# A change to a kernel

A Trainium2 kernel in raw Bass. Each change is traced through the code before it is run; then its result is given, and at the end why.

## The inputs

From the reference program:

~~~python
D_MODEL = 1024
BATCH = 1
SEQ = 1024
DEPTH = 1
D_MIX = 2 * D_MODEL
ATTN_WIDTH = D_MIX // 2
V_HEAD_DIM = 128
QK_HEAD_DIM = V_HEAD_DIM // 2
ATTN_HEADS = ATTN_WIDTH // V_HEAD_DIM
Q_WIDTH = ATTN_HEADS * 2 * QK_HEAD_DIM
K_WIDTH = ATTN_HEADS * 2 * QK_HEAD_DIM
V_WIDTH = ATTN_HEADS * V_HEAD_DIM
LRU_WIDTH = D_MIX - ATTN_WIDTH
LRU_BLOCKS = 8
LRU_BLOCK = LRU_WIDTH // LRU_BLOCKS
LRU_C = 8.0
CONV_WIDTH = 4
Q_BLOCK = 128
NORM_EPS = 1e-6
IN_SPLITS = (Q_WIDTH, K_WIDTH, V_WIDTH, ATTN_WIDTH, LRU_WIDTH, LRU_WIDTH)
D_IN_PROJ = sum(IN_SPLITS)
SPLIT_POINTS = tuple(int(v) for v in np.cumsum(IN_SPLITS)[:-1])
SSD_D_INNER = 1024
SSD_HEAD_DIM = 64
SSD_HEADS = SSD_D_INNER // SSD_HEAD_DIM
SSD_GROUPS = 2
SSD_STATE = 128
SSD_CONV = 4
SSD_CHUNK = 128
SSD_CONV_DIM = SSD_D_INNER + 2 * SSD_GROUPS * SSD_STATE
ATTN_HEAD_DIM = 128
ATTN_HEADS_PER_GROUP = 4
DILATED_GROUPS = ((128, 1), (512, 4), (2048, 16))
ATTN_WIDTH_2 = ATTN_HEADS_2 * ATTN_HEAD_DIM
EPS = 1e-6
def setup_inputs(seed=0):
    out = dict(first_inputs(seed))
    for name, value in second_inputs(seed + 1).items():
        if name != "x":
            out[name + "_2"] = value
    return out
def setup_inputs(seed=0):
    import zlib
    import numpy as np
    out = dict(_drawn_inputs(seed))
    spreads = {}
    factors = {'lambda_q1': 3.446,
     'lambda_q2': 8.0,
     'b_rgate': 8.0,
     'b_igate': 8.0,
     'b_ada_2': 3.487,
     'conv_b_2': 8.0,
     'd_skip_2': 8.0,
     'ssd_norm_w_2': 5.191,
     'q_norm_w_2': 8.0,
     'k_norm_w_2': 8.0,
     'pool_scale_2': 4.861}
    for name, (base, spread) in spreads.items():
        noise = np.random.default_rng([zlib.crc32(name.encode()), seed]).standard_normal(out[name].shape)
        drawn = base * np.exp(spread * noise) if base else spread * noise
        out[name] = __import__('jax').numpy.asarray(drawn.astype(out[name].dtype))
    for name, factor in factors.items():
        out[name] = (out[name] * factor).astype(out[name].dtype)
    return out
~~~

## The kernel

This version passes the check below. Parts that the changes do not touch are left out, as marked.

~~~python
import math
from contextlib import ExitStack
import concourse.bass as bass
import numpy as np
from concourse import mybir
F32 = mybir.dt.float32
F32R = mybir.dt.float32r
BF16 = mybir.dt.bfloat16
ALU = mybir.AluOpType
ACT = mybir.ActivationFunctionType
AX = mybir.AxisListType.X
ds = bass.ds
P = 128
D = 1024
T = 1024
KT = D // P
TT = T // P
HALF = 512
HEADS = 8
# ... lines 20 to 29 left out
ATT_SLABS = 4 * HEADS
# ... lines 31 to 33 left out
OUT1_0 = ATT_0 + ATT_SLABS
DT_0 = OUT1_0 + OUT1_SLABS
# ... lines 36 to 41 left out
DL_ROUNDS = 4
# ... lines 43 to 56 left out
    at = 0
# ... lines 58 to 70 left out
        self.sem, self.base, self.off, self.var, self.per = sem, 0, 0, None, 0
# ... lines 72 to 87 left out
def make_core(nc, ctx):
# ... lines 89 to 92 left out
    def at(name, kb, shape, dt=F32):
        size = 4 * int(np.prod(shape[1:]))
        assert kb * 1024 + size <= k.top, (name, kb, size)
        return nc.alloc_sbuf_tensor_at(name, shape, dt, offset=base + int(kb * 1024))[:]
    def sem(name):
        return ctx.enter_context(nc.semaphore(name))
    k.at, k.sem = at, sem
# ... lines 100 to 107 left out
    k.H, k.Y, k.W = 30, 94, 158
    k.F = k.Y
    k.hhi = at("h_hi", k.H, [P, KT, T], F32R)
    k.hlo = at("h_lo", k.H + 32, [P, KT, T], F32R)
    k.bank = [ctx.enter_context(nc.psum_tensor(f"proj_bank{c}", [P, HALF], F32)) for c in range(2)]
    k.aux = ctx.enter_context(nc.psum_tensor("aux_banks", [P, 6, HALF], F32))
# ... lines 114 to 124 left out
    k.s_hi = sem("slab_hi_made")
    k.s_begun = sem("slab_begun")
    k.s_split = sem("slab_split")
    k.s_proj = sem("chunk_projected")
    k.s_stage = sem("stage_ended")
    k.s_vstep = sem("dve_step")
    k.s_astep = sem("act_step")
    k.vstep, k.astep = Count(k.s_vstep), Count(k.s_astep)
    k.s_sum, k.s_var, k.s_col, k.s_spread = sem("norm_summed"), sem("norm_var"), sem("norm_rstd"), sem("norm_spread")
    k.s_normed, k.s_high, k.s_low = sem("normed"), sem("normed_high"), sem("normed_low")
    k.s_gates, k.s_mixed = sem("branch_gates"), sem("branch_mixed")
    k.s_x = [sem(f"x_loaded_{i}") for i in range(KT // X_TILES)]
    k.norms, k.splits, k.branches = 0, 0, 0
    k.stage = 0
    return k
def param(k, name, i=0, n=1):
    a, _ = PARAM_COLS[name]
    return k.par[:, a + i:a + i + n]
def param_dyn(k, name, i, step=1):
    a, _ = PARAM_COLS[name]
    return k.par[:, ds(i * step + a, 1)]
def begin(k, eng):
    if k.stage:
        eng.wait_ge(k.s_stage, 3 * k.stage)
def end(k, eng):
    eng.drain().then_inc(k.s_stage, 1)
def project(k, pe, slab, slot, chunk, bank, hi, lo, ks=range(KT), first=True, last=True, counts=True, ready=None):
    if chunk == 0:
        pe.wait_ge(k.s_split, slab + 1)
    cols = slice(chunk * HALF, (chunk + 1) * HALF)
    ks = list(ks)
    for a, (wk, xk) in enumerate((i, i) if isinstance(i, int) else i for i in ks):
        if ready is not None and chunk == 0 and (a == 0 or len(ready) == 2):
            pe.wait_ge(ready[0], ready[1] + (xk + 1 if len(ready) == 2 else ready[2]))
        pe.matmul(bank, k.whi[:, slot, wk, :], hi[:, xk, cols], start=first and a == 0, stop=False)
# ... lines 160 to 166 stand in the diff
    def _(pool):
        def one(slab, slot, round_, reuse):
            pool.wait_ge(k.s_raw[slot], (round_ + 1) * 16)
            if reuse:
                pool.wait_ge(k.s_proj, slab * 2 - 2)
            pool.sem_inc(k.s_begun, 1)
            pool.tensor_copy(k.whi[:, slot], k.raw[:, slot]).then_inc(k.s_hi, 1)
            pool.wait_ge(k.s_hi, slab + 1)
            pool.tensor_tensor(k.wlo[:, slot], k.raw[:, slot], k.whi[:, slot].bitcast(F32), ALU.subtract).then_inc(k.s_split, 1)
        one(0, 0, 0, False)
        one(1, 1, 0, False)
        with pool.Fori(1, N_SLABS // 2) as i:
            for s in range(2):
                one(i * 2 + s, s, i, True)
        if N_SLABS % 2:
            one(N_SLABS - 1, 0, N_SLABS // 2, True)
def load_slab(k, sp, wts, slab, slot, reuse):
    if reuse:
        sp.wait_ge(k.s_split, slab - 1)
    src = wts[slab] if isinstance(slab, int) else wts[ds(slab, 1)].rearrange("a p k m -> (a p) k m")
    sp.dma_start(k.raw[:, slot], src).then_inc(k.s_raw[slot], 16)
def softplus_dve(k, dve, act_exp_done, out, e, relu, s, s2, p):
    v = k.vstep
    dve.wait_ge(*act_exp_done)
    v.settle(dve, dve.tensor_scalar(s, e, 2.0, None, ALU.add))
    v.settle(dve, dve.reciprocal(s2, s))
    v.settle(dve, dve.tensor_tensor(s, e, s2, ALU.mult))
    v.settle(dve, dve.tensor_tensor(s2, s, s, ALU.mult))
    v.settle(dve, dve.tensor_scalar(p, s2, 2.0 / 19.0, None, ALU.mult))
    for n in range(17, 1, -2):
        v.settle(dve, dve.scalar_tensor_tensor(p, p, 2.0 / n, s2, ALU.add, ALU.mult))
# ... lines 198 to 230 left out
        mm = pe.matmul(k.aux[0:1, bank0 + c, :], k.ones, sq[:, t % 2, c * HALF:(c + 1) * HALF], start=t == 0, stop=t == KT - 1)
    mm.then_inc(s_used, 1)
def sums_out(k, act, row, bank0, s_used):
    act.wait_ge(s_used, KT)
    act.activation(row, k.aux[0:1, bank0:bank0 + 2, :].rearrange("p a b -> p (a b)"), ACT.Copy)
# ... lines 236 to 263 left out
def norm_split_stage(k, block, src, ssum, gain, shift, tmp):
# ... lines 265 to 272 left out
    def _(dve):
        dve.wait_ge(k.s_spread, spread)
        def low(t):
            dve.wait_ge(k.s_high, done + t + 1)
            hi = k.hhi[:, t, :].bitcast(F32)
            if shift is None:
                ins = dve.tensor_tensor(k.hlo[:, t, :], tmp[:, t % 2], hi, ALU.subtract)
            else:
                ins = dve.scalar_tensor_tensor(k.hlo[:, t, :], tmp[:, t % 2], shift(t), hi, ALU.add, ALU.subtract)
            ins.then_inc(k.s_low, 1)
        for t in range(KT):
# ... lines 284 to 286 left out
            if t >= 1:
                low(t - 1)
        low(KT - 1)
        end(k, dve)
    @block.scalar
    def _(act):
        for t in range(KT):
            act.wait_ge(k.s_normed, done + t + 1)
            if shift is None:
                ins = act.activation(k.hhi[:, t, :], tmp[:, t % 2], ACT.Copy)
# ... lines 297 to 301 left out
def setup_stage(k, block, xT, params, consts, wts):
# ... lines 303 to 305 left out
    k.lamt = k.at("lambda_tmp", k.Y, [P, 8])
    k.one64 = k.at("ones_square", k.Y + 1, [P, P])
# ... lines 308 to 326 left out
def vectors_stage(k, block):
    tmp = k.at("setup_tmp", k.Y + 0.25, [P, 7, 8])
# ... lines 329 to 347 left out
def lru_stage(k, block, wts, gate_w, ada_w):
# ... lines 349 to 354 left out
    k.y = k.at("y", k.Y, [P, 2 * KT, T])
    s_gw, s_ada, s_ada_used = k.sem("gate_w_loaded"), [k.sem(f"ada_loaded_{i}") for i in range(2)], k.sem("ada_used")
    s_evac, s_conv, s_gates, s_sig = k.sem("lru_evacuated"), k.sem("lru_conv_made"), k.sem("lru_gates"), k.sem("lru_sigmoids")
# ... lines 358 to 361 left out
    k.banks_read = (s_evac, 2 * LRU_SLABS + 2)
    EV, AD = 2, 6
    @block.sync
    def _(sp):
        with sp.Fori(0, LRU_BLOCKS) as n:
# ... lines 367 to 372 left out
    def _(pe):
# ... lines 374 to 379 left out
        pe.sem_inc(s_evac, EV)
        with pe.Fori(0, LRU_BLOCKS) as n:
            for s in range(2):
                for c in range(2):
                    pe.wait_ge(s_evac, n * 4 + (2 * s + c + 1))
                    project(k, pe, n * 2 + (LRU_0 + s), s, c, k.bank[c][:], k.hhi, k.hlo, ready=h_ready)
# ... lines 386 to 400 left out
    def _(act):
# ... lines 402 to 404 left out
        act.sem_inc(s_sig, 1)
        flat = k.aux[:].rearrange("p a b -> p (a b)")
        def x_in(n, c):
            act.wait_ge(s_conv, n + 1)
            act.wait_ge(k.s_proj, n * 4 + (2 * LRU_0 + c + 1))
            act.activation(xpad[:, 3 + c * HALF:3 + (c + 1) * HALF], k.bank[c][:], ACT.Copy).then_inc(s_evac, 1)
        def rest(n, last):
            for c in range(2):
                act.wait_ge(k.s_proj, n * 4 + (2 * LRU_0 + 3 + c))
                act.activation(k.y[:, ds(n + KT, 1), c * HALF:(c + 1) * HALF].rearrange("p a b -> p (a b)"),
                               k.bank[c][:], ACT.Silu).then_inc(s_evac, 1)
# ... lines 416 to 422 left out
            if not last:
# ... lines 424 to 426 left out
            if not last:
# ... lines 428 to 430 left out
        with act.Fori(0, LRU_BLOCKS - 1) as n:
# ... lines 432 to 437 left out
    def _(dve):
        begin(k, dve)
        dve.sem_inc(s_ada_used, 2)
        dve.memset(acc[:], 0.0).then_inc(s_ada_used, 1)
        dve.sem_inc(s_conv, 1)
        dve.sem_inc(s_y, 1)
        dve.sem_inc(s_col, 1)
# ... lines 445 to 460 left out
        with dve.Fori(0, LRU_BLOCKS) as n:
            v.enter(n, 7)
            dve.wait_ge(s_evac, n * 4 + (EV + 2))
# ... lines 464 to 481 left out
            v.settle(dve, ins)
            v.settle(dve, dve.tensor_tensor_scan(u[:], a[:], g[:], 0.0, ALU.mult, ALU.add))
            dve.wait_ge(s_evac, n * 4 + (EV + 4))
            yt = k.y[:, ds(n + KT, 1), :].rearrange("p a b -> p (a b)")
            dve.tensor_tensor(yt, u[:], yt, ALU.mult).then_inc(s_y, 1)
        v.leave(LRU_BLOCKS)
        columns(LRU_BLOCKS)
        dve.wait_ge(s_lam, 2)
        v.settle(dve, dve.tensor_scalar(k.lamt[:, 4:5], k.lamt[:, 1:2], -1.0, LAM_INIT, ALU.mult, ALU.add))
        dve.tensor_tensor(k.lam, k.lamt[:, 4:5], k.lamt[:, 0:1], ALU.add)
        end(k, dve)
    k.stage += 1
def attention_stage(k, block):
    qt = k.at("att_q", k.W, [P, 2, T])
    kt = k.at("att_k", k.W + 8, [P, 2, T])
    vtok = k.at("att_v", k.W + 16, [P, 2, TT, P])
    vt = k.at("att_v_features", k.W + 24, [P, T])
    p = k.at("att_p", k.W + 28, [P, 2, T])
    wt = k.at("att_w_turned", k.W + 36, [P, TT, P])
    o = k.at("att_o", k.W + 40, [P, T])
    sq = k.at("att_o_squared", k.W + 44, [P, T])
    nmax, total, inv, lr = (k.small[:, 48 + 4 * i:50 + 4 * i] for i in range(4))
    mx = k.small[:, 64:66]
    score, turn, out = k.aux[:, 0:4, :], k.aux[:, 4, :], k.aux[:, 5, :]
    s_evac = k.sem("att_evacuated")
    s_score = k.sem("att_scored")
    s_nmax = k.sem("att_max")
    s_exp = k.sem("att_exp")
    s_w = k.sem("att_w")
    s_turned, s_turn_free = k.sem("att_turned"), k.sem("att_turn_read")
    s_out, s_out_free = k.sem("att_out"), k.sem("att_out_read")
# ... lines 513 to 518 stand in the diff
    FIRST, EACH = 2, sum(GROUPS) + 5
    def uses(h):
        return FIRST if isinstance(h, int) and h == 0 else h * EACH + (FIRST - 3)
    class Turns:
        def __init__(self, h):
            self.start, self.n = uses(h), 0
        def next(self):
            self.n += 1
            return self.start + self.n
        def done(self):
            return self.start + self.n
    def heads(eng, one):
        one(0, 0, False, True)
        with eng.Fori(0, (HEADS - 2) // 2) as m:
            for b in range(2):
                one(m * 2 + (1 + b), 1 - b, True, True)
        one(HEADS - 1, 1, True, False)
    @block.tensor
    def _(pe):
        pe.wait_ge(*k.banks_read)
        pe.sem_inc(s_evac, 2)
        def half(h, i):
            use = h * 8 + i
            pe.wait_ge(s_evac, use + 1)
            project(k, pe, h * 4 + (ATT_0 + i // 2), (i // 2) % 2, i % 2, k.bank[i % 2][:], k.hhi, k.hlo)
        def scores(h, par, i, step):
            if i == 0:
                pe.wait_ge(s_evac, h * 8 + (2 + 4))
            pe.wait_ge(s_exp, step * 2 + 2)
            keys = (i + 1) * P
            for c in range(2):
                rows = slice(c * QK, (c + 1) * QK)
                q = qt[rows, par, i * P:(i + 1) * P]
                for a in range(0, i * P, HALF):
                    n = min(HALF, i * P - a)
                    pe.matmul(score[:, 2 * c + a // HALF, 0:n], q, kt[rows, par, a:a + n], start=True, stop=True)
                a = (i * P) % HALF
                own = score[:, 2 * c + i * P // HALF, a:a + P]
                pe.matmul(own, q, kt[rows, par, i * P:keys], start=True, stop=False)
                mm = pe.matmul(own, k.mask[:, 0], k.mask[:, 1], start=False, stop=True)
                mm.then_inc(s_score, 1)
        def turn_group(turns, ins):
            pe.wait_ge(s_turn_free, turns.next())
            for a, x in enumerate(ins):
                mm = pe.transpose(turn[:, a * P:(a + 1) * P], x, k.ident)
            mm.then_inc(s_turned, 1)
        def values(turns, h, a):
            pe.wait_ge(s_evac, h * 8 + (2 + 6))
            turn_group(turns, [vt[:, j * P:(j + 1) * P] for j in range(4 * a, 4 * a + 4)])
        def statistics(turns, h):
            pe.wait_ge(s_sq, h + 1)
            pe.wait_ge(s_turn_free, turns.next())
            for j in range(TT):
                mm = pe.matmul(turn[:, j:j + 1], sq[:, j * P:(j + 1) * P], k.ones, start=True, stop=True)
            mm.then_inc(s_turned, 1)
        def spread(turns, h, a):
            pe.wait_ge(s_col, h + 1)
            pe.wait_ge(s_turn_free, turns.next())
            for j in range(4):
# ... lines 578 to 583 stand in the diff
                pe.wait_ge(s_w, h * TT + (i + 1))
                for a in range(0, i + 1, 4):
                    turn_group(turns, [p[:, 0, j * P:(j + 1) * P] for j in range(a, min(a + 4, i + 1))])
                    if a == 0:
                        if i < TT - 1:
                            scores(h, par, i + 1, h * TT + (i + 1))
                        elif more:
                            scores(h + 1, 1 - par, 0, h * TT + TT)
                turned = turns.done()
                if after and i == STATS:
# ... lines 594 to 599 stand in the diff
                    values(turns, h + 1, i - VALUES[0])
                if i % 4 == 0:
                    pe.wait_ge(s_out_free, h * 2 + (i // 4 + 1))
                pe.wait_ge(s_turn_free, turned + 1)
                for j in range(i + 1):
                    mm = pe.matmul(out[:, (i % 4) * P:(i % 4 + 1) * P], vtok[:, par, j, :], wt[:, j, :], start=j == 0, stop=j == i)
                if i % 4 == 3:
                    mm.then_inc(s_out, 1)
        for i in range(8):
            half(0, i)
            if i == 1:
                k.last_sums()
        first = Turns(0)
        first.start = 0
        for a in range(2):
            values(first, 0, a)
        scores(0, 0, 0, 0)
        heads(pe, one)
        last = Turns(HEADS)
        last.start = uses(HEADS) - 2
        statistics(last, HEADS - 1)
        for a in range(2):
            spread(last, HEADS - 1, a)
        end(k, pe)
    @block.scalar
    def _(act):
        begin(k, act)
        act.sem_inc(s_exp, 2)
        act.sem_inc(s_out_free, 1)
        def half(h, par, i):
            act.wait_ge(k.s_proj, h * 8 + (2 * ATT_0 + i + 1))
            cols = slice((i % 2) * HALF, (i % 2 + 1) * HALF)
            bank = k.bank[i % 2][:]
            if i // 2 == 3:
                ins = act.activation(k.y[:, ds(h, 1), cols].rearrange("p a b -> p (a b)"), bank, ACT.Silu)
            else:
                ins = act.activation((qt[:, par, cols], kt[:, par, cols], vt[:, cols])[i // 2], bank, ACT.Copy)
            ins.then_inc(s_evac, 1)
        def softmax(step, i, used):
            keys = (i + 1) * P
            act.wait_ge(s_nmax, step + 1)
            act.wait_ge(s_turned, used)
            flat = score.rearrange("p (c a) b -> p c (a b)", c=2)
            for c in range(2):
                act.activation(p[:, c, 0:keys], flat[:, c, 0:keys], ACT.Exp, bias=nmax[:, c:c + 1], scale=SCALE,
                               accum_out=total[:, c:c + 1]).then_inc(s_exp, 1)
        def square(h):
            act.wait_ge(s_out_free, h * 2 + 3)
            act.activation(sq[:], o[:], ACT.Square).then_inc(s_sq, 1)
# ... lines 649 to 656 stand in the diff
                    softmax(h * TT + (i + 1), i + 1, used)
                elif more:
# ... lines 659 to 664 stand in the diff
                        act.wait_ge(s_y, h + 1)
                    act.activation(o[:, (i // 4) * HALF:(i // 4 + 1) * HALF], out, ACT.Copy).then_inc(s_out_free, 1)
                if after and i == STATS:
                    root(h - 1)
                    used = used + 1
                if after and i in SPREADS:
                    used = used + 1
                if more and i in VALUES:
                    used = used + 1
            square(h)
        for i in range(8):
            half(0, 0, i)
        softmax(0, 0, 2)
        heads(act, one)
        root(HEADS - 1)
        end(k, act)
    @block.vector
    def _(dve):
        begin(k, dve)
        dve.sem_inc(s_turn_free, 1)
        dve.sem_inc(s_y, 1)
        v = k.vstep
        def maxima(step, i):
            keys = (i + 1) * P
            flat = score.rearrange("p (c a) b -> p c (a b)", c=2)
            for c in range(2):
                dve.wait_ge(s_score, step * 2 + (c + 1))
                ins = dve.tensor_reduce(mx[:, c:c + 1], flat[:, c, 0:keys], AX, ALU.max)
            v.settle(dve, ins)
            dve.tensor_scalar(nmax, mx, -SCALE, None, ALU.mult).then_inc(s_nmax, 1)
        def weights(step, i):
            keys = (i + 1) * P
            dve.wait_ge(s_exp, step * 2 + 4)
            v.settle(dve, dve.reciprocal(inv, total))
            v.settle(dve, dve.tensor_scalar(lr[:, 0:1], inv[:, 1:2], k.lam, None, ALU.mult))
            v.settle(dve, dve.tensor_scalar(p[:, 1, 0:keys], p[:, 1, 0:keys], lr[:, 0:1], None, ALU.mult))
            dve.scalar_tensor_tensor(p[:, 0, 0:keys], p[:, 0, 0:keys], inv[:, 0:1], p[:, 1, 0:keys], ALU.mult, ALU.subtract).then_inc(s_w, 1)
        def turned(turns):
            dve.wait_ge(s_turned, turns.next())
        def values(turns, par, a):
            turned(turns)
            dve.tensor_copy(vtok[:, par, 4 * a:4 * a + 4, :].rearrange("p a b -> p (a b)"), turn).then_inc(s_turn_free, 1)
        def statistics(turns, h):
            turned(turns)
            dve.tensor_scalar(k.stat, turn[:, 0:TT], 1.0 / P, EPS, ALU.mult, ALU.add).then_inc(s_turn_free, 1)
            dve.wait_ge(s_turn_free, turns.done() + 1)
            dve.sem_inc(s_var, 1)
        def inverse(h):
            dve.wait_ge(s_root, h + 1)
            dve.reciprocal(k.rstd, k.stat).then_inc(s_col, 1)
        def spread(turns, h, a):
            cols = slice(a * HALF, (a + 1) * HALF)
            yt = k.y[:, ds(h, 1), cols].rearrange("p a b -> p (a b)")
            turned(turns)
            ins = dve.scalar_tensor_tensor(o[:, cols], o[:, cols], k.subg, turn, ALU.mult, ALU.mult)
            ins.then_inc(s_turn_free, 1)
            dve.wait_ge(s_turn_free, turns.done() + 1)
# ... lines 722 to 729 stand in the diff
                for a in range(0, i + 1, 4):
                    n = min(4, i + 1 - a)
                    turned(turns)
                    dve.tensor_copy(wt[:, a:a + n, :].rearrange("p a b -> p (a b)"), turn[:, 0:n * P]).then_inc(s_turn_free, 1)
                    if a == 0 and goes_on:
                        maxima(step, nxt)
                if after and i == STATS:
# ... lines 737 to 742 stand in the diff
                    values(turns, 1 - par, i - VALUES[0])
                if after and i == STATS:
                    inverse(h - 1)
        first = Turns(0)
        first.start = 0
        for a in range(2):
            values(first, 0, a)
        maxima(0, 0)
        weights(0, 0)
        one(0, 0, False, True)
        with dve.Fori(0, (HEADS - 2) // 2) as m:
            v.enter(m, 2 * TT * 4)
            for b in range(2):
                one(m * 2 + (1 + b), 1 - b, True, True)
        v.leave((HEADS - 2) // 2)
        one(HEADS - 1, 1, True, False)
        last = Turns(HEADS)
        last.start = uses(HEADS) - 2
        statistics(last, HEADS - 1)
        inverse(HEADS - 1)
        for a in range(2):
            spread(last, HEADS - 1, a)
# ... lines 765 to 794 stand in the diff
                cols = slice(c * HALF, (c + 1) * HALF)
                act.wait_ge(k.s_proj, f * 4 + (2 * OUT1_0 + 3 + c))
                act.activation(sq[:, cols], k.bank[c][:], ACT.Square)
                act.activation(k.o1[:, ds(f, 1), cols].rearrange("p a b -> p (a b)"), k.bank[c][:], ACT.Copy).then_inc(s_evac, 1)
        end(k, act)
# ... lines 800 to 808 stand in the diff
            dve.wait_ge(s_evac, f * 2 + 4)
            dve.tensor_tensor(k.ssum, k.ssum, sq, ALU.add).then_inc(s_added, 1)
        end(k, dve)
    k.stage += 1
def post_norm_stage(k, block, xT):
    spread, rb = rstd_stage(k, block, k.ssum, D, 0)
    xr = k.at("x_again", k.H, [P, KT, T])
    k.x1 = k.at("x1", k.Y, [P, KT, T])
    tmp = k.at("post_tmp", k.W + 40, [P, 2, T])
    sq = k.at("x1_squared", k.Y + 32, [P, 2, T])
    k.ssum1 = k.at("x1_sum", k.Y + 40, [1, T])
    s_t, s_x1, s_sq, s_add = k.sem("post_normed"), k.sem("x1_made"), k.sem("x1_squares"), k.sem("x1_added")
    @block.tensor
    def _(pe):
        for t in range(KT):
            sum_squares(k, pe, sq, t, 2, s_sq, s_add)
        end(k, pe)
    @block.scalar
    def _(act):
        for i in range(KT // X_TILES):
            act.dma_start(xr[:, i * X_TILES:(i + 1) * X_TILES], xT[i * X_TILES:(i + 1) * X_TILES].rearrange("k p t -> p k t")).then_inc(k.s_x[i], 16)
        for t in range(KT):
            act.wait_ge(s_x1, t + 1)
            act.dma_start(k.x1d[t], k.x1[:, t]).then_inc(k.s_spill, 16)
            if t >= 2:
                act.wait_ge(s_add, t - 1)
            act.activation(sq[:, t % 2], k.x1[:, t], ACT.Square).then_inc(s_sq, 1)
        sums_out(k, act, k.ssum1, 2, s_add)
        end(k, act)
    @block.vector
    def _(dve):
# ... lines 840 to 847 left out
def rest_of_slabs(k, block, wts):
    @block.sync
    def _(sp):
        with sp.Fori(LRU_SLABS // 2 + 1, N_SLABS // 2) as i:
# ... lines 852 to 863 left out
def ssd_norm_stage(k, block):
# ... lines 865 to 868 left out
    GT = KT // 2
    s_var, s_root, s_col, s_b = (k.sem(f"ssd_norm_{n}") for n in ("var", "root", "rstd", "spread"))
    s_h, s_hi, k.s_slo = k.sem("ssd_normed"), k.sem("ssd_high"), k.sem("ssd_low")
# ... lines 872 to 883 left out
    def _(act):
# ... lines 885 to 887 left out
        for t in range(KT):
            act.wait_ge(s_h, t + 1)
            act.activation(k.shi[:, t], tmp[:, t % 2], ACT.Copy).then_inc(s_hi, 1)
        end(k, act)
    @block.vector
    def _(dve):
# ... lines 894 to 897 left out
        def low(t):
            dve.wait_ge(s_hi, t + 1)
            dve.tensor_tensor(k.slo[:, t], tmp[:, t % 2], k.shi[:, t].bitcast(F32), ALU.subtract).then_inc(k.s_slo, 1)
        for t in range(KT):
# ... lines 902 to 907 left out
            if t >= 1:
                low(t - 1)
        low(KT - 1)
        end(k, dve)
    k.stage += 1
def ssd_inputs_stage(k, block):
# ... lines 914 to 917 left out
    COLS = CHUNKS * SSD_HEADS
# ... lines 919 to 925 left out
    s_evac, s_conv, s_silu = k.sem("ssd_evacuated"), k.sem("ssd_convolved"), k.sem("ssd_silu")
# ... lines 927 to 933 left out
    sums, last = k.aux[:, 1, 0:COLS], k.aux[:, 2, 0:COLS]
    sum_rows = k.aux[0:SSD_HEADS, 3:5, :].rearrange("p a b -> p (a b)")
    @block.tensor
    def _(pe):
        pe.wait_ge(k.s_split, DT_0 + 1)
        for c in range(2):
# ... lines 940 to 947 left out
            mm.then_inc(k.s_proj, 1)
        pe.wait_ge(s_evac, 2)
# ... lines 950 to 952 left out
        with pe.Fori(0, CV_TILES // 2) as m:
            for b in range(2):
                for c in range(2):
                    pe.wait_ge(s_evac, m * 4 + (2 * b + c + 1))
                    project(k, pe, m * 2 + (CV_0 + b), (CV_0 + b) % 2, c, k.bank[c][:], k.hhi, k.hlo)
        pe.wait_ge(s_dta, 1)
        pe.matmul(sums, k.tri, dta, start=True, stop=True).then_inc(s_cols, 1)
        pe.wait_ge(s_evac, 2 * CV_TILES + 1)
        project(k, pe, Z_0, Z_0 % 2, 0, k.bank[0][:], k.hhi, k.hlo)
        pe.wait_ge(s_read, 1)
        pe.matmul(last, k.lastrow, cols_of(k.acol), start=True, stop=True).then_inc(s_cols, 1)
# ... lines 964 to 968 left out
    def _(act):
        begin(k, act)
        for c in range(2):
            act.wait_ge(k.s_proj, 2 * DT_0 + c + 1)
            act.activation(dt_rows[:, c * HALF:(c + 1) * HALF], k.bank[c][0:SSD_HEADS, :], ACT.Identity, bias=param(k, "dt_bias")[0:SSD_HEADS]).then_inc(s_evac, 1)
# ... lines 974 to 979 left out
        def tile_in(i, b):
            act.wait_ge(s_conv, i + 1)
            for c in range(2):
                act.wait_ge(k.s_proj, i * 2 + (2 * CV_0 + c + 1))
                act.activation(xpad[:, b, 3 + c * HALF:3 + (c + 1) * HALF], k.bank[c][:], ACT.Copy).then_inc(s_evac, 1)
# ... lines 985 to 988 left out
        with act.Fori(0, CV_TILES // 2 - 1) as m:
# ... lines 990 to 998 left out
        act.activation(cols_of(k.cdec), last, ACT.Exp)
        act.wait_ge(s_cols, 3)
        act.activation(acr, sum_rows, ACT.Copy).then_inc(s_dec, 1)
# ... lines 1002 to 1005 left out
    def _(dve):
        begin(k, dve)
        dve.sem_inc(s_conv, 2)
        dve.sem_inc(s_silu, 2)
# ... lines 1010 to 1016 left out
        with dve.Fori(0, CV_TILES // 2) as m:
            v.enter(m, 6)
            for b in range(2):
                dve.wait_ge(s_evac, m * 4 + (2 * b + 4))
# ... lines 1021 to 1033 left out
        dve.tensor_tensor(cols_of(k.dlast), last, cols_of(k.acol), ALU.subtract).then_inc(s_diff, 1)
        end(k, dve)
    k.stage += 1
def ssd_mix_stage(k, block):
# ... lines 1038 to 1056 left out
    GT = KT // 2
# ... lines 1058 to 1063 left out
    def _(pe):
        def z_half(n, c):
            if n:
                pe.wait_ge(s_z, 2 * n + c - 1)
            project(k, pe, Z_0 + n, (Z_0 + n) % 2, c, k.bank[c][:], k.hhi, k.hlo)
# ... lines 1069 to 1125 left out
        pe.sem_inc(k.s_gates, 2)
        pe.sem_inc(k.s_mixed, 2)
        end(k, pe)
    @block.scalar
    def _(act):
# ... lines 1131 to 1137 left out
        def pair_of(g, i, pair, last=False):
            for c in range(2):
                cols = slice(c * HALF, (c + 1) * HALF)
                act.wait_ge(k.s_proj, i * 4 + (2 * (Z_0 + GT * g + pair) + c + 1))
                dst = (k.cv[:, ds(i * 2 + g, 1), cols] if pair == 0 else szb[:, ds(i, 1), cols]).rearrange("p a b -> p (a b)")
                act.activation(dst, k.bank[c][:], ACT.Silu).then_inc(s_z, 1)
                for b in range(2 if c == 0 else 0):
# ... lines 1145 to 1147 left out
                    if not last:
# ... lines 1149 to 1154 left out
        with act.Fori(0, GH // 4) as i:
# ... lines 1156 to 1159 left out
        for i in range(GH // 4):
            for pair in range(2):
                pair_of(1, i, pair, last=i == GH // 4 - 1 and pair == 1)
# ... lines 1163 to 1165 left out
    def _(dve):
        begin(k, dve)
        dve.sem_inc(s_y, 2)
        for g in range(2):
# ... lines 1170 to 1195 left out
            with dve.Fori(0, GH // 2) as i:
                v.enter(i, 2)
                for b in range(2):
# ... lines 1199 to 1203 left out
                    v.settle(dve, dve.tensor_tensor(mc, ab[:, b].rearrange("p (c l) -> p c l", c=CHUNKS), col, ALU.subtract))
# ... lines 1205 to 1227 left out
def open_gates(k, block, first):
    @block.tensor
    def _(pe):
        pe.wait_ge(*k.banks_read)
        for c in range(2):
            project(k, pe, first, first % 2, c, k.bank[c][:], k.hhi, k.hlo)
def gated_out_stage(k, block, first, hi, lo, tiles, mix, gate, ready, opens=False, prior=None):
# ... lines 1235 to 1240 left out
    def _(pe):
        def outputs(f):
            for c in range(2):
                pe.wait_ge(k.s_mixed, f * 2 + (done + c + 1))
                project(k, pe, f * 2 + (first + 1), (first + 1) % 2, c, out[:, c, :], hi, lo, range(tiles), ready=ready)
        with pe.Fori(0, KT - 1) as f:
            outputs(f)
            for c in range(2):
                pe.wait_ge(k.s_gates, f * 2 + (done + c + 3))
                project(k, pe, f * 2 + (first + 2), first % 2, c, k.bank[c][:], k.hhi, k.hlo)
# ... lines 1251 to 1253 left out
    def _(act):
        begin(k, act)
        with act.Fori(0, KT) as f:
            for c in range(2):
                act.wait_ge(k.s_proj, f * 4 + (2 * first + c + 1))
# ... lines 1259 to 1262 left out
    def _(dve):
# ... lines 1264 to 1266 left out
        with dve.Fori(0, KT) as f:
            v.enter(f, 0 if opens else 2)
            for c in range(2):
                dve.wait_ge(k.s_proj, f * 4 + (2 * first + c + 3))
# ... lines 1271 to 1293 left out
def dilated_stage(k, block, bias, mix):
# ... lines 1295 to 1308 left out
    s_evac = k.sem("dil_evacuated")
# ... lines 1310 to 1325 left out
    k.banks_read = (s_evac, 6 * DIL_HEADS + 2)
# ... lines 1327 to 1330 left out
    def rounds(eng, one):
        for g in range(GROUPS):
            one(0, g, True)
        with eng.Fori(0, DL_ROUNDS - 2) as m:
# ... lines 1335 to 1350 left out
    def _(pe):
        begin(k, pe)
        def half(j, g, i):
            first = DL_0 + 3 * g + i // 2
            pe.wait_ge(s_evac, j * 18 + (6 * g + i + 1))
            project(k, pe, j * DL_ROUND + first, first % 2, i % 2, k.bank[i % 2][:], k.hhi, k.hlo)
        def statistics(j, g, i):
            pe.wait_ge(s_evac, j * 18 + (6 * g + 4 + 2))
# ... lines 1359 to 1368 left out
        def values(j, g):
            pe.wait_ge(s_evac, j * 18 + (6 * g + 6 + 2))
# ... lines 1371 to 1374 left out
        def scores(j, g):
            pe.wait_ge(s_norm, j * 3 + (g + 1))
            before = blocks_before(g)
            for b in range(TT):
# ... lines 1379 to 1382 left out
                if g == GROUPS - 1 and b < 2:
                    mm.then_inc(k.s_proj, 1)
# ... lines 1385 to 1404 left out
        def one(j, g, more):
            values(j, g)
            scores(j, g)
            if more:
# ... lines 1409 to 1415 left out
            if more:
                half(*after(j, g), 3)
            product(j, g)
            if more:
# ... lines 1420 to 1434 left out
    def _(act):
        begin(k, act)
        act.sem_inc(s_evac, 2)
        act.sem_inc(s_o, 1)
        def load_bias(j, g):
            act.dma_start(bias_in[:, g], bias[DL_ROUNDS * g + j] if isinstance(j, int) else bias[ds(j + DL_ROUNDS * g, 1)].rearrange("a p w -> (a p) w")).then_inc(s_bin[g], 16)
        def half(j, g, i):
            d = DILATIONS[g]
            n = HALF // d
            act.wait_ge(k.s_proj, j * (2 * DL_ROUND) + (2 * DL_0 + 6 * g + i + 1))
            own = lambda a: a.rearrange("p (r i) -> p r i", r=d)[:, :, (i % 2) * n:(i % 2 + 1) * n]
            bank = k.bank[i % 2][:].rearrange("p (i r) -> p r i", r=d)
            if i // 2 == 2:
                act.activation(own(vt), bank, ACT.Copy).then_inc(s_evac, 1)
            else:
                act.activation(own((q, kk)[i // 2][:, g]), bank, ACT.Copy)
                act.activation(own(sq[:, i // 2]), bank, ACT.Square).then_inc(s_evac, 1)
# ... lines 1452 to 1460 left out
        def store(j, g):
            act.wait_ge(s_pv, j * 3 + (g + 1))
            act.activation(oext[:, g, :, 0:P], out, ACT.Copy).then_inc(s_o, 1)
# ... lines 1464 to 1468 left out
            elif g == 1:
# ... lines 1470 to 1476 left out
        def one(j, g, more):
            nxt = after(j, g)
            if more:
# ... lines 1480 to 1485 left out
            if more:
                for i in (1, 2):
                    half(*nxt, i)
            if combines(j, g):
                act.wait_ge(k.s_cturn, j)
                dst = k.heads[:, j - 1] if isinstance(j, int) else k.heads[:, ds(j - 1, 1)].rearrange("p a b -> p (a b)")
                act.activation(dst, k.turned, ACT.Copy).then_inc(s_head, 1)
            if more:
# ... lines 1494 to 1497 left out
            if more:
# ... lines 1499 to 1514 left out
    def _(dve):
        begin(k, dve)
        dve.sem_inc(s_pt, 1)
        dve.sem_inc(s_bias, 1)
        for g in range(GROUPS):
            dve.sem_inc(s_stored[g], 1)
# ... lines 1521 to 1550 left out
        def one(j, g, more):
# ... lines 1552 to 1556 left out
            if more:
# ... lines 1558 to 1564 left out
def combine_math(k, dve, loaded, factors):
# ... lines 1566 to 1571 left out
    dve.tensor_tensor(e, by_token[:, :, :, P], mx.unsqueeze(2).broadcast_to([P, TT, GROUPS]), ALU.subtract).then_inc(k.s_cdist, 1)
# ... lines 1573 to 1584 left out
        mm = pe.transpose(k.turned[:, b * P:(b + 1) * P], k.rows[:, 0, b, 0:P], k.ident)
# ... lines 1586 to 1596 left out
def combine_stage(k, block, mix):
    F = k.F
    k.ahi, k.alo = (k.at(f"dil_{n}", F + 32 + 16 * i, [P, DL_ROUNDS, T], F32R) for i, n in enumerate(("hi", "lo")))
    s_hi, k.s_alo = k.sem("dil_high"), k.sem("dil_low")
    k.s_mix_in = k.sem("mix_again")
    last = DL_ROUNDS - 1
    parts = lambda t: k.heads[:, t] if t < last else k.turned
# ... lines 1604 to 1609 left out
    def _(act):
        begin(k, act)
        combine_load(k, act, last)
        for t in range(DL_ROUNDS):
            if t == last:
                combine_factors(k, act, DL_ROUNDS)
                act.wait_ge(k.s_cturn, DL_ROUNDS)
            act.activation(k.ahi[:, t], parts(t), ACT.Copy).then_inc(s_hi, 1)
        act.wait_ge(k.s_alo, last)
# ... lines 1619 to 1622 left out
    def _(dve):
        begin(k, dve)
        for t in range(DL_ROUNDS):
            if t == last:
                combine_math(k, dve, (k.s_crows, 48 * DL_ROUNDS), (k.s_cexp, DL_ROUNDS))
            dve.wait_ge(s_hi, t + 1)
            dve.tensor_tensor(k.alo[:, t], parts(t), k.ahi[:, t].bitcast(F32), ALU.subtract).then_inc(k.s_alo, 1)
        end(k, dve)
    k.stage += 1
def pool_stage(k, block):
# ... lines 1633 to 1642 left out
    def _(pe):
        begin(k, pe)
        with pe.Fori(0, KT // 2) as m:
            for b in range(2):
                for c in range(2):
                    pe.wait_ge(s_u, m * 4 + (2 * b + c + 1))
                    project(k, pe, m * 2 + (U_0 + b), (U_0 + b) % 2, c, k.bank[c][:], k.hhi, k.hlo)
        end(k, pe)
    @block.scalar
    def _(act):
        begin(k, act)
        act.sem_inc(s_u, 2)
        def u_in(f):
            if f >= 2:
                act.wait_ge(s_diff, f - 1)
            for c in range(2):
                act.wait_ge(k.s_proj, 2 * U_0 + 2 * f + c + 1)
                act.activation(u[:, f % 2, PAD + c * HALF:PAD + (c + 1) * HALF], k.bank[c][:], ACT.Copy).then_inc(s_u, 1)
        u_in(0)
        for f in range(KT):
# ... lines 1663 to 1665 left out
            act.activation(k.phi[:, f], tmp[:, (f // 2 + 1) % 2, PAD:], ACT.Copy).then_inc(k.s_phi, 1)
        end(k, act)
    @block.vector
    def _(dve):
        begin(k, dve)
        v.settle(dve, dve.memset(u[:, :, 0:PAD], 0.0))
        for f in range(KT):
# ... lines 1673 to 1685 left out
            v.settle(dve, dve.scalar_tensor_tensor(diff, src[:, PAD:], 1.0 / w, own, ALU.mult, ALU.subtract))
            v.settle(dve, dve.tensor_tensor(diff[:, 0:w - 1], src[:, PAD:PAD + w - 1], k.inv_count[:, 0:w - 1], ALU.mult))
            dve.tensor_tensor(diff[:, 0:w - 1], diff[:, 0:w - 1], own[:, 0:w - 1], ALU.subtract).then_inc(s_diff, 1)
            dve.wait_ge(k.s_phi, f + 1)
            dve.tensor_tensor(k.plo[:, f], diff, k.phi[:, f].bitcast(F32), ALU.subtract).then_inc(k.s_plo, 1)
        end(k, dve)
    k.stage += 1
def pool_mix_stage(k, block):
    s_mix = k.sem("pool_mixed")
    GT = 2
# ... lines 1696 to 1699 left out
    def _(pe):
        for i in range(KT // GT):
# ... lines 1702 to 1704 left out
            for t in range(GT):
# ... lines 1706 to 1708 left out
                for c in range(2):
                    project(k, pe, slab, slab % 2, c, bank(f, c), k.phi, k.plo, [(4 * gg + 2 * a + t, GT * i + a) for a in range(GT)],
                            counts=t == GT - 1 and c == 1)
# ... lines 1712 to 1714 left out
    def _(act):
        begin(k, act)
        for i in range(KT // GT):
            act.wait_ge(s_mix, i + 1)
            for t in range(GT):
                f = GT * i + t
                for c in range(2):
                    act.activation(k.phi[:, f, c * HALF:(c + 1) * HALF], bank(f, c), ACT.Copy, scale=param(k, "pool_scale", f)).then_inc(k.s_phi, 1)
        end(k, act)
    @block.vector
    def _(dve):
        begin(k, dve)
        for i in range(KT // GT):
            for t in range(GT):
                f = GT * i + t
                for c in range(2):
                    cols = slice(c * HALF, (c + 1) * HALF)
                    dve.wait_ge(k.s_phi, KT + 4 * i + 2 * t + c + 1)
                    dve.scalar_tensor_tensor(k.plo[:, f, cols], bank(f, c), param(k, "pool_scale", f), k.phi[:, f, cols].bitcast(F32),
                                             ALU.mult, ALU.subtract).then_inc(k.s_plo, 1)
        end(k, dve)
    k.stage += 1
def mixer_out_stage(k, block, mix):
# ... lines 1738 to 1740 left out
    s_hi, s_lo, s_x1, s_read = k.sem("mix_high"), k.sem("mix_low"), k.sem("x1_again"), k.sem("mixer_out_read")
# ... lines 1742 to 1744 left out
    def _(pe):
        pe.wait_ge(*k.banks_read)
        pe.sem_inc(s_read, 2)
        with pe.Fori(0, KT // 2) as m:
            for b in range(2):
                for c in range(2):
                    pe.wait_ge(s_read, m * 4 + (2 * b + c + 1))
                    project(k, pe, m * 2 + (WO_0 + b), (WO_0 + b) % 2, c, k.bank[c][:], k.hhi, k.hlo, ready=(s_lo, 0))
        end(k, pe)
    @block.scalar
    def _(act):
        act.wait_ge(k.s_proj, 2 * (PO_0 + 2 * (KT - 1)) + 2)
        for t in range(KT):
            act.wait_ge(*mixed(t))
            act.activation(k.hhi[:, t], mix[:, t], ACT.Copy).then_inc(s_hi, 1)
# ... lines 1760 to 1764 left out
    def _(dve):
        for t in range(KT):
            dve.wait_ge(s_hi, t + 1)
            dve.tensor_tensor(k.hlo[:, t], mix[:, t], k.hhi[:, t].bitcast(F32), ALU.subtract).then_inc(s_lo, 1)
        begin(k, dve)
        dve.wait_ge(s_lo, KT)
        v.settle(dve, dve.memset(k.ssum2, 0.0))
        dve.wait_ge(s_x1, 16 * KT)
        with dve.Fori(0, KT) as f:
            v.enter(f, 2)
            for c in range(2):
                dve.wait_ge(k.s_proj, f * 2 + (2 * WO_0 + c + 1))
# ... lines 1777 to 1785 left out
def ffn_stage(k, block, out):
# ... lines 1787 to 1789 left out
    s_read, s_sq, s_hi, s_lo = k.sem("ffn_read"), k.sem("ffn_squared"), k.sem("ffn_high"), k.sem("ffn_low")
# ... lines 1791 to 1794 left out
    def _(pe):
        pe.sem_inc(s_x2, 2)
        with pe.Fori(0, FF_QUARTERS) as r:
            for f in range(KT):
                for c in range(2):
# ... lines 1800 to 1803 left out
                    project(k, pe, r * (2 * KT) + (FF_0 + f), (FF_0 + f) % 2, c, k.bank[c][:], k.hhi, k.hlo, ready=h_ready if f == 0 else None)
            for f in range(KT):
                slab, slot = r * (2 * KT) + (FF_0 + KT + f), (FF_0 + KT + f) % 2
                if f == 0:
                    pe.wait_ge(s_lo, r * KT + KT)
                    for c in range(2):
                        pe.wait_ge(s_read, r * (2 * KT) + (2 * KT + c - 1))
                        project(k, pe, slab, slot, c, k.bank[c][:], fhi, flo, range(KT - 2), last=False, counts=False)
                    for c in range(2):
                        pe.wait_ge(s_lo, r * KT + (KT + 2))
                        project(k, pe, slab, slot, c, k.bank[c][:], fhi, flo, range(KT - 2, KT), first=False)
                    continue
                for c in range(2):
                    pe.wait_ge(s_x2, r * (2 * KT) + (2 * f + c + 1))
                    project(k, pe, slab, slot, c, k.bank[c][:], fhi, flo)
        end(k, pe)
    @block.scalar
    def _(act):
        begin(k, act)
        with act.Fori(0, FF_QUARTERS) as r:
            def high(f):
                act.wait_ge(s_sq, r * KT + (f + 1))
                act.activation(fhi[:, f], act2[:, f % 2], ACT.Copy).then_inc(s_hi, 1)
            for f in range(KT):
                act.wait_ge(s_lo, r * KT + (f + 1))
                for c in range(2):
                    act.wait_ge(k.s_proj, r * ROUND + (2 * FF_0 + 2 * f + c + 1))
                    act.activation(act2[:, f % 2, c * HALF:(c + 1) * HALF], k.bank[c][:], ACT.Copy).then_inc(s_read, 1)
                if f:
                    high(f - 1)
            high(KT - 1)
        end(k, act)
    @block.vector
    def _(dve):
        begin(k, dve)
        dve.sem_inc(s_lo, 2)
        with dve.Fori(0, FF_QUARTERS) as r:
            def low(f):
                dve.wait_ge(s_hi, r * KT + (f + 1))
                dve.tensor_tensor(flo[:, f], act2[:, f % 2], fhi[:, f].bitcast(F32), ALU.subtract).then_inc(s_lo, 1)
            for f in range(KT):
                dve.wait_ge(s_read, r * (2 * KT) + (2 * f + 2))
                dve.scalar_tensor_tensor(act2[:, f % 2], act2[:, f % 2], 0.0, act2[:, f % 2], ALU.max, ALU.mult).then_inc(s_sq, 1)
                if f:
                    low(f - 1)
            low(KT - 1)
            dve.wait_ge(s_lo, r * KT + (KT + 2))
            dve.wait_ge(s_x2, r * (2 * KT) + 2)
            for f in range(KT):
                for c in range(2):
                    dve.wait_ge(k.s_proj, r * ROUND + (2 * FF_0 + 2 * KT + 2 * f + c + 1))
# ... lines 1855 to 1865 left out
def build(nc, ins, out, scratch):
    with ExitStack() as ctx:
# ... lines 1868 to 1874 left out
        sq = k.at("pre_sq", k.Y + 2, [P, 2, T])
        ssum = k.at("pre_sum", k.Y + 10, [P, T])
        square_sum_stage(k, block, lambda t: k.xt[:, t], sq, ssum)
        params_in(k, block)
        tmp = k.at("pre_tmp", k.Y + 14, [P, 2, T])
# ... lines 1880 to 1895 left out
        gated_out_stage(k, block, SO_0, k.shi, k.slo, KT, mix, gate, (k.s_slo, 0), opens=True)
# ... lines 1897 to 1928 left out
def pack(i):
# ... lines 1930 to 1935 left out
    for h in range(HEADS):
# ... lines 1937 to 1975 left out
def constants():
    a, b = np.arange(P)[:, None], np.arange(P)[None, :]
    last = np.broadcast_to(a == P - 1, (P, P))
    return np.concatenate([np.eye(P), np.where(b <= a, 0.0, NEG), a <= b, last, 1.0 / np.broadcast_to(np.arange(1, N_CONST - INV + 1), (P, N_CONST - INV))], 1).astype(np.float32)
def dilated_bias():
    base = 2.0 ** (-8.0 / 8)
    more = 2.0 ** (-8.0 / 16)
    slopes = [base ** (n + 1) for n in range(8)] + [more ** (n + 1) for n in range(0, 8, 2)]
# ... lines 1984 to 2009 left out
~~~

## The check

Each version is built for the chip and then run in the instruction-level simulator with its race detector on. The run must end, and the outputs must be finite and agree with the reference within bounds. A version can fail by a data race, a semaphore race, a deadlock, NaN or inf, wrong values, a read of memory that it has not written, or a refusal by the build. The simulator fills memory that was never written with NaN and refuses most reads of bytes that still belong to an earlier tile.

## Change 1, to the kernel above

~~~diff
--- before.py
+++ after.py
@@ -160,7 +160,7 @@
         pe.matmul(bank, k.whi[:, slot, wk, :], lo[:, xk, cols], start=False, stop=False)
         mm = pe.matmul(bank, k.wlo[:, slot, wk, :], hi[:, xk, cols], start=False, stop=last and a == len(ks) - 1)
     if counts:
-        mm.then_inc(k.s_proj, 1)
+        mm.then_inc(k.s_proj, int(counts))
 def weight_split(k, block):
     nc = k.nc
     @block.gpsimd
@@ -513,6 +513,9 @@
     s_sq, s_root = k.sem("att_squared"), k.sem("att_root")
     s_var, s_col = k.sem("att_var"), k.sem("att_rstd")
     s_y = k.sem("att_y")
+    k.yhi = k.at("y_hi", k.H, [P, 2 * KT, T], F32R)
+    k.ylo = k.at("y_lo", k.Y, [P, 2 * KT, T], F32R)
+    k.s_yhi, k.s_ylo = k.sem("y_high"), k.sem("y_low")
     SCALE = QK ** -0.5
     STATS, SPREADS, VALUES = 1, (2, 3), (6, 7)
     GROUPS = [-(-(i + 1) // 4) for i in range(TT)]
@@ -578,6 +581,12 @@
                 mm = pe.matmul(turn[:, j * P:(j + 1) * P], k.rstd[:, 4 * a + j:4 * a + j + 1].to_broadcast([P, P]),
                                k.ident, start=True, stop=True)
             mm.then_inc(s_turned, 1)
+        def recurrent(t):
+            if t == 0:
+                pe.wait_ge(s_evac, HEADS * 8 + 2)
+            pe.wait_ge(k.s_ylo, t + 1)
+            for c in range(2):
+                project(k, pe, OUT1_0 + 1, 1, c, k.bank[c][:], k.yhi, k.ylo, [(t, t + KT)], first=t == 0, last=False, counts=False)
         def one(h, par, after, more):
             turns = Turns(h)
             for i in range(TT):
@@ -594,6 +603,8 @@
                     statistics(turns, h - 1)
                 if more:
                     half(h + 1, i)
+                else:
+                    recurrent(i)
                 if after and i in SPREADS:
                     spread(turns, h - 1, i - SPREADS[0])
                 if more and i in VALUES:
@@ -649,8 +660,12 @@
         def root(h):
             act.wait_ge(s_var, h + 1)
             act.activation(k.stat, k.stat, ACT.Sqrt).then_inc(s_root, 1)
+        def high(t):
+            act.activation(k.yhi[:, KT + t, :], k.y[:, KT + t, :], ACT.Copy).then_inc(k.s_yhi, 1)
         def one(h, par, after, more):
             used = uses(h)
+            if not more:
+                high(0)
             for i in range(TT):
                 used = used + GROUPS[i]
                 if i < TT - 1:
@@ -659,6 +674,8 @@
                     softmax(h * TT + TT, 0, used)
                 if more:
                     half(h + 1, 1 - par, i)
+                elif i < TT - 1:
+                    high(i + 1)
                 if i % 4 == 3:
                     act.wait_ge(s_out, h * 2 + (i // 4 + 1))
                     if i == 3:
@@ -722,8 +739,13 @@
             ins = dve.tensor_tensor(yt, yt, o[:, cols], ALU.mult)
             if a == 1:
                 ins.then_inc(s_y, 1)
+        def low(t):
+            dve.wait_ge(k.s_yhi, t + 1)
+            dve.tensor_tensor(k.ylo[:, KT + t, :], k.y[:, KT + t, :], k.yhi[:, KT + t, :].bitcast(F32), ALU.subtract).then_inc(k.s_ylo, 1)
         def one(h, par, after, more):
             turns = Turns(h)
+            if not more:
+                low(0)
             for i in range(TT):
                 step, nxt = (h * TT + (i + 1), i + 1) if i < TT - 1 else (h * TT + TT, 0)
                 goes_on = i < TT - 1 or more
@@ -737,6 +759,8 @@
                     statistics(turns, h - 1)
                 if goes_on:
                     weights(step, nxt)
+                    if not more:
+                        low(i + 1)
                 if after and i in SPREADS:
                     spread(turns, h - 1, i - SPREADS[0])
                 if more and i in VALUES:
@@ -765,30 +789,30 @@
         end(k, dve)
     k.stage += 1
 def out_project_stage(k, block):
-    k.yhi = k.at("y_hi", k.H, [P, 2 * KT, T], F32R)
-    k.ylo = k.at("y_lo", k.Y, [P, 2 * KT, T], F32R)
     k.o1 = k.at("out1", k.W, [P, KT, T])
     sq = k.at("out1_squared", k.W + 32, [P, T])
     k.ssum = k.at("out1_sum", k.W + 36, [P, T])
-    s_hi, s_lo = k.sem("y_high"), k.sem("y_low")
     s_evac, s_added = k.sem("out1_evacuated"), k.sem("out1_added")
     @block.tensor
     def _(pe):
         begin(k, pe)
-        with pe.Fori(0, KT) as f:
+        for c in range(2):
+            project(k, pe, OUT1_0, 0, c, k.bank[c][:], k.yhi, k.ylo, first=False, ready=(k.s_ylo, KT),
+                    counts=4 * c)
+        with pe.Fori(0, KT - 1) as f:
             for s in range(2):
                 for c in range(2):
                     if s == 0:
-                        pe.wait_ge(s_evac, f * 2 + (c + 1))
-                    project(k, pe, f * 2 + (OUT1_0 + s), s, c, k.bank[c][:], k.yhi, k.ylo,
-                            [(i, i + KT * s) for i in range(KT)], s == 0, s == 1, ready=(s_lo, 0))
+                        pe.wait_ge(s_evac, f * 2 + (c + 3))
+                    project(k, pe, f * 2 + (OUT1_0 + 2 + s), s, c, k.bank[c][:], k.yhi, k.ylo,
+                            [(i, i + KT * s) for i in range(KT)], s == 0, s == 1)
         end(k, pe)
     @block.scalar
     def _(act):
         begin(k, act)
         act.sem_inc(s_evac, 2)
-        for t in range(2 * KT):
-            act.activation(k.yhi[:, t, :], k.y[:, t, :], ACT.Copy).then_inc(s_hi, 1)
+        for t in range(KT):
+            act.activation(k.yhi[:, t, :], k.y[:, t, :], ACT.Copy).then_inc(k.s_yhi, 1)
         with act.Fori(0, KT) as f:
             act.wait_ge(s_added, f + 1)
             for c in range(2):
@@ -800,9 +824,9 @@
     @block.vector
     def _(dve):
         begin(k, dve)
-        for t in range(2 * KT):
-            dve.wait_ge(s_hi, t + 1)
-            dve.tensor_tensor(k.ylo[:, t, :], k.y[:, t, :], k.yhi[:, t, :].bitcast(F32), ALU.subtract).then_inc(s_lo, 1)
+        for t in range(KT):
+            dve.wait_ge(k.s_yhi, KT + t + 1)
+            dve.tensor_tensor(k.ylo[:, t, :], k.y[:, t, :], k.yhi[:, t, :].bitcast(F32), ALU.subtract).then_inc(k.s_ylo, 1)
         dve.memset(k.ssum, 0.0).then_inc(s_added, 1)
         with dve.Fori(0, KT) as f:
             dve.wait_ge(s_added, f + 1)
~~~

### Trace

1. Hunks in order.
- `project`: the increment of `k.s_proj` becomes `int(counts)`.
- `attention_stage` setup: `k.yhi` (at `k.H`), `k.ylo` (at `k.Y`), `k.s_yhi` and `k.s_ylo` are now made here.
- PE: `recurrent(t)` accumulates slab `OUT1_0 + 1`, slot 1, into `k.bank[0]` and `k.bank[1]`, called in the last head only.
- ACT: `high(t)` writes `k.yhi[:, KT + t]`, in the last head only.
- DVE: `low(t)` writes `k.ylo[:, KT + t]` over `k.y[:, KT + t]`, in the last head only.
- `out_project_stage` PE: slab `OUT1_0` is peeled, with counts 0 then 4; the loop has `KT - 1` trips, base `OUT1_0 + 2`, and `s_evac` offset `c + 3`.
- `out_project_stage` ACT and DVE: only tiles 0..7 are split, waiting on `k.s_yhi` from `KT + t + 1`.

2. Addresses. `k.H` = 30, `k.Y` = 94 and `k.W` = 158 KiB. `k.yhi` is 16 × 4 KiB = 64 KiB, covering 30..94. `k.hhi` is 30..62 and `k.hlo` is 62..94. So `yhi[:, 8 + t]` lies at 62 + 4t, exactly on `hlo[:, t]`. `k.ylo` coincides with `k.y` tile for tile, at 94..158. Attention's own buffers begin at 158. No new bytes are needed beyond the ranges already used.

3. Can ACT overwrite `hlo` while PE still projects? `high(0)` stands at the head of `one(7, ...)`. Before it, in `one(6, ...)` at i = 7, ACT ran `half(7, 1 - par, 7)`, which waits `k.s_proj >= 7*8 + (2*ATT_0 + 8)`. That is the last attention projection: 64 halves past `2*ATT_0`. The increment rides on its last matmul, and the Trainium skill's TensorE page states that MATMULs start and complete in program order. Every printed PE read of `hlo` in attention has therefore finished. `if more: half(...) else: recurrent(i)` issues no further `hlo` read in head 7. The earlier writer of `hlo` lies behind `begin(k, act)`.

4. Source of `high` and `low`. `k.y[:, 8..15]` is written in the LRU stage by `dve.tensor_tensor(yt, u[:], yt, ALU.mult)` at index `n + KT`. Both `begin(k, act)` and `begin(k, dve)` follow that stage's drains. Within attention, `half` with `i // 2 == 3` and `spread` touch `y[:, h]` with h < 8 only. `low(t)` waits `k.s_yhi >= t + 1`, so ACT's read of `y[:, KT + t]` precedes the in-place write. Element positions match, and the operands are all SBUF, fp32 read and F32R written, as in the removed code. Their start partitions are all 0, so the quadrants agree.

5. Counts in head 7. ACT: `high(0)`, then `high(i + 1)` for i = 0..6, eight in all. DVE: `low(0)`, then `low(i + 1)` after `weights` where `goes_on`, which for `more` False is i = 0..6, eight. PE: `recurrent(i)` for i = 0..7 waits `k.s_ylo >= 1..8`. These agree.

6. Does the new waiting form a cycle?
- Start: DVE `low(0)` needs ACT past `square(6)`. That needs `s_out` from PE's product at i = 7 of head 6, which needs DVE turn copies belonging to `one(6, ...)`, all issued before `low(0)`. No head-7 DVE work is required.
- Trip i = 0: ACT does `softmax(57, 1)` then `high(1)`. DVE does `weights(57, 1)`, which already waits for that softmax, then `low(1)`. PE has issued `scores(7, 1, 1)` before `recurrent(0)`, which of `s_ylo` wants only `>= 1`.
- Trip i = 3: PE `recurrent(3)` wants 4, supplied by `low(3)` at trip 2. ACT's `act.wait_ge(s_out, ...)` comes after `high(4)`, so PE's product is not behind an ACT item waiting on it.
- Trip i = 7: PE wants 8, from `low(7)` at trip 6.
7. DVE neighbours. `low` has no `settle`, so `v.enter(m, 2 * TT * 4)` is undisturbed, and head 7 follows `v.leave`. `low` reads nothing that `weights` or `spread` writes. On ACT, `high` shares no bytes with `softmax`, `root` or the `o` copy.

8. Banks. At t = 0 PE waits `s_evac >= HEADS * 8 + 2` = 66. Supply is `pe.sem_inc(s_evac, 2)` plus 64 evacuations = 66, so both banks are read out. `first=t == 0` starts bank 0 for c = 0 and bank 1 for c = 1. Afterwards everything up to t = 7 has start False. Could another start clear the written bits meanwhile? `score`, `turn` and `out` are in `k.aux`, other banks; the Trainium skill's PSUM page limits the clear to the output's 2 KiB bank. The peeled project uses `first=False` and closes with stop True. No printed line writes `k.bank` between.

9. Weights. Was the pairing kept? The old s = 1 used slab `OUT1_0 + 1`, pairs `(i, i + KT)`; `recurrent` uses `(t, t + KT)` and slot 1. Its split, in `one`, needs `k.s_proj >= 2*(OUT1_0 + 1) - 2` = 2·OUT1_0, reached by `half(7, 7)`. `load_slab` for it needs `s_split >= OUT1_0`, whose split needs 2·OUT1_0 − 2. Both are met before `recurrent(0)`. The lines of `rest_of_slabs` after its loop header are left out.

10. The jump by 4. Chunk 0 has counts 0, so the `if` skips it. Chunk 1 adds 4, giving 2·OUT1_0 + 4. Pool's split of slab `OUT1_0 + 2` wants +2 and the next wants +4; both come after all reads of slots 0 and 1, since chunk 1 is last. Was anything needed at +1..+3 to let chunk 1 proceed? ACT wants +3 and +4 for f = 0, with complete sums at the jump. Nobody in the PE path before chunk 1 waits for them. Only PE increments this semaphore. The size 4 on an engine instruction departs from the skill's overview, which lists compute semaphores by 1; another of its pages says only "can", and this code already adds 2 through `sem_inc`. No printed builder line refuses it, leaving some doubt.

11. Peeled readiness. `ready=(k.s_ylo, KT)` with xk = 0..7 wants 9..16 in chunk 0. DVE brings 9..16 after `k.s_yhi >= 9..16`. Chunk 1 follows in PE order. All `yhi` and `ylo` tiles are then ready, so dropping `ready` in the loop loses nothing: tiles 8..15 were ready at `s_ylo >= 8`.

12. Loop. f = 0 wants `s_evac` 3 and 4: `sem_inc` 2 plus the two evacuations of tile 0. f = 3 wants 9 and 10, after output tile 3. f = 6 wants 15 and 16, after tile 6, using slabs `OUT1_0 + 14` and `+ 15`. The total rise in `s_proj` is 4 + 7·4 = 32, as before. ACT at its f = 1 waits +7, which is slab `OUT1_0 + 3` chunk 0: 4 + 2 + 1 = 7. Other callers pass True or a boolean, hence 1 or skipped.

13. Weighing. The riskiest access is `yhi[:, 8 + t]` over `hlo[:, t]` during attention; ACT's `act.wait_ge(k.s_proj, h * 8 + (2 * ATT_0 + i + 1))` for h = 7, i = 7 closes it. Carrying open sums across the stage is covered by `s_evac >= 66` and unshared banks. The sum order changes only rounding. The increment of 4 and the unseen loader lines leave small uncertainty. The version is expected to pass.

Verdict before the run: it passes the check (chance of passing: 87 in 100).

### Result

The version passed the check.

## Why change 1 passed

A near version failed with a semaphore race:

~~~text
SemaphoreRace: Pool (I-108) waits for semaphore $105 chunk_projected >= 98, which can be met by PE (I-4325) (incremented it to 97), PE (I-4349) (incremented it to 98) and also by PE (I-4350) (incremented it to 100): on hardware the wait may pass after either.
~~~

From that version to this one:

~~~diff
--- before.py
+++ after.py
@@ -161,5 +161,5 @@
         mm = pe.matmul(bank, k.wlo[:, slot, wk, :], hi[:, xk, cols], start=False, stop=last and a == len(ks) - 1)
     if counts:
-        mm.then_inc(k.s_proj, 1)
+        mm.then_inc(k.s_proj, int(counts))
 def weight_split(k, block):
     nc = k.nc
@@ -798,6 +798,6 @@
         begin(k, pe)
         for c in range(2):
-            project(k, pe, OUT1_0, 0, c, k.bank[c][:], k.yhi, k.ylo, first=False, ready=(k.s_ylo, KT))
-        pe.sem_inc(k.s_proj, 2)
+            project(k, pe, OUT1_0, 0, c, k.bank[c][:], k.yhi, k.ylo, first=False, ready=(k.s_ylo, KT),
+                    counts=4 * c)
         with pe.Fori(0, KT - 1) as f:
             for s in range(2):
~~~

The easiest place to break is the `k.s_proj` account around the peeled slab. `recurrent` uses `counts=False`, so slab `OUT1_0 + 1` adds nothing, and the peeled slab must bring the whole 4 for both.

The near version let each peeled chunk add 1 and then issued `pe.sem_inc(k.s_proj, 2)`. Its message gives 97, 98 and 100, so the count stood at 96 = 2·`OUT1_0`, and `OUT1_0` is 48. Pool's `pool.wait_ge(k.s_proj, slab * 2 - 2)` for slab 50 asks for 98. The two chunk increments can meet it, but so can 96 + 2 from the separate increment. The Trainium skill's PSUM page says that a sequencer instruction waits only for earlier ones to be dispatched, not completed. Pool could then overwrite `k.whi[:, slot]` in slot 0 while peeled matmuls still read it.

Here `counts=4 * c` skips chunk 0, and `mm.then_inc(k.s_proj, int(counts))` puts 4 on the last matmul of chunk 1. One completion takes the count from 96 to 100. It alone meets Pool's waits for 98 and 100, after the last read of both slots. The deciding rule, that an increment which a wait did not count, but by which it can also be met, must be ordered after that wait or after the increments it counted, is what the message's race rests on. The page supplies the hardware reason.

The trace in hindsight. The forecast was right. Step 10 decided it: chunk 0 adds nothing, and the single 4 rides on the last peeled matmul, behind every read of slots 0 and 1. It did not ask whether a second increment could meet the wait for 98, which is what the near run exposes.

Step 9 is false in "whose split needs 2·OUT1_0 − 2". A wait for `s_split >= OUT1_0` is met by slab `OUT1_0 - 1`, whose split waits for 2·`OUT1_0` − 4, that is 92. The conclusion stands, since 92 comes before 96.

Step 9 also rested partly on the left-out lines of `rest_of_slabs`. The pass settles, for build and simulator, step 10's doubt about an increment of 4 on a matmul; on a chip, not run.

To carry over. When peeled or uncounted matmuls leave a semaphore short, check that the missing amount is ordered after the last matmul that reads the guarded slots, as when it rides on that matmul, and that no separate `sem_inc` can meet a waiter's threshold before those matmuls complete.
